# A change to a kernel

A Trainium2 kernel in Tile for eight cores. Each change is traced through the code before it is run; then its result is given, and at the end why.

## The inputs

From the reference program:

~~~python
D_MODEL = 1024
BATCH = 1
SEQ = 2048
DEPTH = 1
N_META = 16
D_MIX = D_MODEL
GLA_HEADS = 4
GLA_DK = D_MIX // 4 // GLA_HEADS
GLA_DV = D_MIX // 2 // GLA_HEADS
GLA_RANK = 16
GLA_TAU = 16.0
GLA_CHUNK = 64
GLA_PAD = GLA_CHUNK - N_META
SWA_HEADS = 8
SWA_KV_HEADS = 2
SWA_GROUP = SWA_HEADS // SWA_KV_HEADS
SWA_HD = D_MIX // 2 // SWA_HEADS
SWA_WINDOW = 128
SWA_BLOCK = 128
ROPE_DIM = SWA_HD // 4
ROPE_THETA = 500000.0
D_FF = 4 * D_MODEL
EPS = 1e-5
IN_SIZES = (GLA_HEADS * GLA_DK,
            GLA_HEADS * GLA_DK,
            GLA_HEADS * GLA_DV,
            GLA_HEADS * GLA_DV,
            GLA_RANK,
            SWA_HEADS * SWA_HD,
            SWA_KV_HEADS * SWA_HD,
            SWA_KV_HEADS * SWA_HD)
D_IN = sum(IN_SIZES)
kernel_name = "hybrid_gla_swa_sink_meta_layer"
_drawn_inputs = setup_float32
def setup_float32(seed: int = 0) -> dict:
    key = jax.random.key(0)
    ks = jax.random.split(key, 14)
    f32 = jnp.float32
    nrm = lambda k, shape, s: jax.random.normal(k, shape, f32) * s
    return {
        "x": nrm(ks[0], (BATCH, SEQ, D_MODEL), 1.0),
        "meta_tokens": nrm(ks[1], (N_META, D_MODEL), 1.0),
        "norm_mix_w": 1.0 + nrm(ks[2], (DEPTH, D_MODEL), 0.02),
        "w_in": nrm(ks[3], (DEPTH, D_MODEL, D_IN), D_MODEL ** -0.5),
        "w_gate_up": nrm(ks[4], (DEPTH, GLA_RANK, GLA_HEADS * GLA_DK), GLA_RANK ** -0.5),
        "b_gate": nrm(ks[5], (DEPTH, GLA_HEADS * GLA_DK), 0.1),
        "gla_norm_w": 1.0 + nrm(ks[6], (DEPTH, GLA_DV), 0.02),
        "sinks": nrm(ks[7], (DEPTH, SWA_HEADS), 1.0),
        "w_out": nrm(ks[8], (DEPTH, D_MIX, D_MODEL), D_MIX ** -0.5),
        "norm_ff_w": 1.0 + nrm(ks[9], (DEPTH, D_MODEL), 0.02),
        "w_ff1": nrm(ks[10], (DEPTH, D_MODEL, D_FF), D_MODEL ** -0.5),
        "w_ff2": nrm(ks[11], (DEPTH, D_FF, D_MODEL), D_FF ** -0.5),
        "final_norm_w": 1.0 + nrm(ks[12], (D_MODEL,), 0.02),
    }
def setup_float32(seed=0):
    import zlib
    import numpy as np
    out = dict(_drawn_inputs(seed))
    spreads = {}
    factors = {'norm_mix_w': 3.112,
     'b_gate': 2.82,
     'gla_norm_w': 6.356,
     'sinks': 64.0,
     'norm_ff_w': 10.108,
     'final_norm_w': 8.265}
    for name, (base, spread) in spreads.items():
        noise = np.random.default_rng([zlib.crc32(name.encode()), seed]).standard_normal(out[name].shape)
        drawn = base * np.exp(spread * noise) if base else spread * noise
        out[name] = __import__('jax').numpy.asarray(drawn.astype(out[name].dtype))
    for name, factor in factors.items():
        out[name] = (out[name] * factor).astype(out[name].dtype)
    return out
def setup_inputs():
    return {k: jnp.asarray(v).astype(jnp.bfloat16) for k, v in setup_float32(0).items()}
~~~

## The kernel

This version passes the check below. Parts that the changes do not touch are left out, as marked.

~~~python
import numpy as np
import ml_dtypes
import concourse.bass as bass
import concourse.tile as tile
from concourse import mybir
from concourse.libnrt import PhysicalAddress, get_dma_mask_from_physical, logical_to_physical_core_id
F32 = mybir.dt.float32
BF = mybir.dt.bfloat16
U16 = mybir.dt.uint16
ACT = mybir.ActivationFunctionType
ALU = mybir.AluOpType
AX = mybir.AxisListType
EPS = 1e-5
NEG = -1e30
GROUPS = [list(range(8))]
def input_shard_spec():
    return {}
def _consts():
    P = 128
    ar = np.arange(P)
    ident = np.eye(P)
    rot = np.zeros((P, P))
    for h in range(2):
        for d in range(8):
            rot[h * 64 + d + 8, h * 64 + d] = -1.0
            rot[h * 64 + d, h * 64 + d + 8] = 1.0
    e0 = np.zeros((P, P))
    e1 = np.zeros((P, P))
    for m in range(P):
        e0[m % 64, m] = 1.0
        e1[64 + m % 64, m] = 1.0
    rep = np.zeros((P, P))
    for h in range(8):
        for j in range(16):
            rep[j, h * 16 + j] = 1.0
    cmt = (ar[:, None] <= ar[None, :]).astype(float)
    tril = cmt.T.copy()
    vmm = np.zeros((P, 8))
    for h in range(8):
        vmm[h * 16:(h + 1) * 16, h] = 1.0
    parts = dict(cmt=cmt, rot=rot, e0=e0, e1=e1, rep=rep, tril=tril, vmm=vmm)
    offs, o = {}, 0
    for k, v in parts.items():
        offs[k] = (o, o + v.shape[1])
        o += v.shape[1]
    shared = np.concatenate(list(parts.values()), axis=1).astype(ml_dtypes.bfloat16)
    inv = 1.0 / (500000.0 ** (np.arange(0, 16, 2, dtype=np.float64) / 16))
    rope = np.zeros((8, P, 800))
    aux = np.zeros((8, P, 84), np.float32)
    for c in range(8):
        pos = np.concatenate([16 + 256 * c - 128 + np.arange(384), np.arange(16)]).astype(np.float64)
        ang = inv[:, None] * pos[None, :]
        cos = np.ones((64, 400))
# ... lines 54 to 56 left out
        rope[c] = np.concatenate([np.tile(cos, (2, 1)), np.tile(sin, (2, 1))], axis=1)
# ... lines 58 to 69 left out
def kernel(tc: tile.TileContext, ins: dict, outs: list) -> None:
# ... lines 71 to 77 left out
    NSH = shared_np.shape[1]
    x2 = ins["x"][0]
    w_in = ins["w_in"][0].rearrange("(k p) c -> p k c", p=128)
    w_out = ins["w_out"][0].rearrange("(k p) c -> p k c", p=128)
# ... lines 82 to 86 left out
    with ExitStack() as es:
        cp = es.enter_context(tc.tile_pool(name="cp", bufs=1))
        wk = es.enter_context(tc.tile_pool(name="wk", bufs=2))
        ps = es.enter_context(tc.tile_pool(name="ps", bufs=4, space=bass.MemoryType.PSUM))
        php = es.enter_context(tc.tile_pool(name="ph", bufs=1))
        wp = es.enter_context(tc.tile_pool(name="wp", bufs=1))
        dr = es.enter_context(tc.tile_pool(name="dr", bufs=1, space=bass.MemoryType.DRAM))
        def T(shape, dt=BF, name="t"):
            return cp.tile(shape, dt, name=name)
        def PH(off, shape, dt=BF, name="ph"):
            return php.tile(shape, dt, name=name, offset=off)
# ... lines 98 to 101 left out
        def W(shape, dt=BF, name="w", bufs=2):
            tag, bufs = tags.get(name, (name, bufs))
            return wk.tile(shape, dt, name=name, tag=tag, bufs=bufs)
        nb = dict(acc=2, tr=2, f=2, o=2)
        def PA(shape=(128, 512), dt=F32, name="pa", tag="acc"):
            return ps.tile(list(shape), dt, name=name, tag=tag, bufs=nb[tag])
        def PT(shape, dt=BF, name="pt", tag="tr"):
            return ps.tile(list(shape), dt, name=name, tag=tag, bufs=nb[tag])
        def PO(shape=(128, 512), dt=F32, name="po"):
            return ps.tile(list(shape), dt, name=name, tag="o", bufs=2)
        V, S, PE, G = nc.vector, nc.scalar, nc.tensor, nc.gpsimd
# ... lines 113 to 122 left out
        ident = T([128, 128], name="ident")
        nc.scalar.dma_start(out=ident[:], in_=ident_d[:, :])
        vec = T([32, 128], name="vec")
        vec2 = T([32, 128], name="vec2")
        wgu = T([128, 256], name="wgu")
# ... lines 128 to 136 left out
        def C(k):
            a, b = offs[k]
            return sh[:, a:b]
        wg = {}
        sizes = dict(b=(1536, 2064), a=(0, 512), d=(512, 1024), c=(2064, 2320), e=(1024, 1536))
        o = 0
        woff = {}
        for k, (lo, hi) in sizes.items():
            woff[k] = o
            o += 8 * (hi - lo) * 2
        hpid = (pid * 256 + 1920) % 2048
        rope = T([128, 800], name="rope")
        aux = T([128, 84], F32, name="aux")
        for k, (lo, hi) in sizes.items():
            t = wp.tile([128, 8, hi - lo], BF, name="win_" + k, offset=woff[k])
# ... lines 152 to 154 left out
            else:
                nc.sync.dma_start(out=t[:], in_=w_in[:, :, lo:hi])
            wg[k] = t
            if k == "d":
                nc.sync.dma_start(out=xhm[:, 0, :], in_=x2[bass.ds(hpid, 128), :])
                nc.sync.dma_start(out=aux[:], in_=aux_d[bass.ds(pid, 1)].rearrange("o p f -> (o p) f"))
                nc.sync.dma_start(out=rope[:], in_=rope_d[bass.ds(pid, 1)].rearrange("o p f -> (o p) f"))
            if k == "c":
                nc.sync.dma_start(out=sh[:], in_=shared_d[:, :])
                t, lo, hi = wb_late
                nc.sync.dma_start(out=t[:, :, 128:], in_=w_in[:, :, lo + 128:hi])
                snk = T([128, 8], name="snk")
                nc.sync.dma_start(out=snk[:], in_=ins["sinks"][0].partition_broadcast(128))
        wo = wp.tile([128, 8, 1024], BF, name="wo", offset=69888)
        for i in range(2):
            nc.sync.dma_start(out=wo[:, :, i * 512:(i + 1) * 512], in_=w_out[:, :, i * 512:(i + 1) * 512])
        fnw = T([128, 1024], name="fnw")
        w1t = []
        held = []
        for i in range(8):
            t = wp.tile([128, 8, 512], BF, name=f"w1_{i}", offset=37120 + i * 8192 if i < 4 else (i - 4) * 8192)
            d = nc.sync.dma_start(out=t[:], in_=w1[:, :, i * 512:(i + 1) * 512])
            w1t.append(t)
            if i:
                held.append(d.ins)
        held.append(nc.sync.dma_start(out=fnw[:], in_=ins["final_norm_w"][:].partition_broadcast(128)).ins)
        w2off = [86272, 90368, 32768] + [69888 + j * 4096 for j in range(4)] + [37120 + j * 4096 for j in range(8)] + [0]
        w2t = []
        for i in range(16):
            t = wp.tile([128, 2, 1024], BF, name=f"w2_{i}", offset=w2off[i])
# ... lines 185 to 187 left out
        d0 = T([128, 2, 272], name="d0")
# ... lines 189 to 194 left out
        G.memset(bdm[64:128, 128:256], 1.0)
        epst = T([128, 1], F32, name="epst")
        V.memset(epst[:], EPS)
        onet = T([128, 1], F32, name="onet")
        V.memset(onet[:], 1.0)
        def cols(v, name):
            pv_ = PT([128, 32])
            PE.transpose(pv_[:], v[:], ident[0:32, 0:32])
            t = T([128, 32], F32, name=name)
            V.tensor_copy(out=t[:], in_=pv_[:])
            return t
        vecT = cols(vec, "vecT")
        nwc, bg = vecT[:, 0:8], vecT[:, 8:10]
        def rstd_of(ss, n, dim, name, rows=128):
            l = W([128, n], F32, name=name + "l")
            S.activation(out=l[0:rows], in_=ss, func=ACT.Ln, scale=1.0 / dim, bias=epst[0:rows])
            r = W([128, n], F32, name=name + "r")
            S.activation(out=r[0:rows], in_=l[0:rows], func=ACT.Exp, scale=-0.5)
            return r
        def evac_scaled(dst, src, col):
            V.tensor_tensor(out=dst[:, 0:4], in0=src[:, 0:4, :], in1=col[:, 0:4, None].to_broadcast([128, 4, 128]), op=ALU.mult)
            for k in range(4, 8):
                S.activation(out=dst[:, k], in_=src[:, k, :], func=ACT.Copy, scale=col[:, k:k + 1])
        uT = PH(0, [128, 8, 512], name="uT")
        G.memset(uT[:, :, 400:512], 0.0)
        def load_norm(s):
            rows = 16 if s == 3 else 128
            sq = W([128, 1024], BF, name="sq")
            ss = W([128, 1], F32, name="ss")
            xs = (xhm[:, 0], xo[:, 0], xo[:, 1], xhm[0:16, 1])[s]
            if s >= 2:
                S.activation(out=sq[0:rows], in_=xs, func=ACT.Square, accum_out=ss[0:rows])
            else:
                V.scalar_tensor_tensor(out=sq[:], in0=xs, scalar=1.0, in1=xs, op0=ALU.mult, op1=ALU.mult, accum_out=ss[:])
            r = rstd_of(ss[0:rows], 1, 1024, "rx", rows)
            xn = W([128, 1024], BF, name="xn")
            V.tensor_scalar(out=xn[0:rows], in0=xs, scalar1=r[0:rows], scalar2=None, op0=ALU.mult)
            pt = PT([128, 8, rows], tag=("tr", "tr", "f", "o")[s])
            for k in range(8):
                PE.transpose(pt[:, k, :], xn[0:rows, k * 128:(k + 1) * 128], ident[0:rows, 0:rows])
            if s == 3:
                V.tensor_tensor(out=uT[:, :, 384:400], in0=pt[:], in1=nwc[:, :, None].to_broadcast([128, 8, 16]), op=ALU.mult)
            else:
                evac_scaled(uT[:, :, s * 128:(s + 1) * 128], pt, nwc)
        for s in (3, 1, 2):
            load_norm(s)
        def projT(w, c0, lo, hi, dst):
            for k in range(8):
                PE.matmul(dst, lhsT=w[:, k, c0:c0 + 128], rhs=uT[:, k, lo:hi], start=(k == 0), stop=(k == 7))
        def projN(w, c0, n, slot, dst):
            for k in range(8):
                PE.matmul(dst, lhsT=uT[:, k, slot * 128:(slot + 1) * 128], rhs=w[:, k, c0:c0 + n], start=(k == 0), stop=(k == 7))
        s16 = 1.0 / 16.0
        pl = PA([128, 272])
        projT(wg["b"], 0, 128, 400, pl[:])
        glr = T([128, 272], name="glr")
        S.copy(out=glr[:], in_=pl[:])
        zmin = PH(8192, [128, 2, 272], F32, name="zmin")
        zabs = PH(10368, [128, 2, 272], F32, name="zabs")
        for p in range(2):
            pz = PA([128, 272], tag=("f", "o")[p])
            PE.matmul(pz[:], lhsT=wgu[:, p * 128:(p + 1) * 128], rhs=glr[:], start=True, stop=True)
            S.activation(out=zabs[:, p, :], in_=pz[:], func=ACT.Abs, bias=bg[:, p:p + 1])
            V.tensor_scalar(out=zmin[:, p, :], in0=pz[:], scalar1=bg[:, p:p + 1], scalar2=0.0, op0=ALU.add, op1=ALU.min)
        S.activation(out=zabs[:], in_=zabs[:], func=ACT.Exp, scale=-1.0)
        S.activation(out=zabs[:], in_=zabs[:], func=ACT.Ln, bias=onet[:])
        V.tensor_tensor(out=zmin[:], in0=zmin[:], in1=zabs[:], op=ALU.subtract)
        B = T([128, 2, 272], F32, name="B")
        V.tensor_tensor_scan(out=B[:].rearrange("p a b -> p (a b)"), data0=d0[:].rearrange("p a b -> p (a b)"), data1=zmin[:].rearrange("p a b -> p (a b)"), initial=0.0, op0=ALU.mult, op1=ALU.add)
        Bo = B[:, :, 0:256]
        B4 = Bo.rearrange("p a (g c) -> p a g c", c=64)
        B2 = Bo.rearrange("p a (g c) -> p a g c", c=128)
        kT = T([128, 2, 272], name="kT")
        for p in range(2):
            pk = PA([128, 272], tag=("acc", "f")[p])
            projT(wg["a"], 256 + p * 128, 128, 400, pk[:])
            S.copy(out=kT[:, p, :], in_=pk[:])
        vt = T([128, 3, 512], name="vt")
        for i, slot in enumerate((1, 2, 3)):
            pv = PA(tag=("o", "acc", "f")[i])
            projN(wg["d"], 0, 512, slot, pv[:])
            (V.tensor_copy if i == 1 else S.copy)(out=vt[:, i, :], in_=pv[:])
        load_norm(0)
        vecT2 = cols(vec2, "vecT2")
        nfc, gnc = vecT2[:, 0:8], vecT2[:, 8:9]
        cos, sin = rope[:, 0:400], rope[:, 400:800]
        kd = PH(34912, [128, 2, 384], name="kd")
        G.memset(kd[:, :, 272:384], 0.0)
        kbd = T([128, 2, 2, 400], name="kbd")
        G.memset(kbd[:], 0.0)
        qbd = PH(32864, [128, 2, 4, 2, 64], name="qbd")
        G.memset(qbd[:], 0.0)
        bend = T([128, 2, 3], F32, name="bend")
        Ed = PH(20992, [128, 2, 272], BF, name="Ed")
        ebl = T([128, 2, 2], F32, name="ebl")
# ... lines 290 to 292 left out
        Sm = T([128, 2, 128], name="Sm")
        gath = PH(28672, [128, 8, 260], name="gath")
        def states():
            V.tensor_scalar(out=bend[:, :, 0:2], in0=B2[:, :, :, 127], scalar1=s16, scalar2=None, op0=ALU.mult)
            V.tensor_scalar(out=bend[:, :, 2:3], in0=B[:, :, 271:272], scalar1=s16, scalar2=None, op0=ALU.mult)
            ptk = PT([128, 6, 128])
            for p in range(2):
                for i, (lo, hi) in enumerate(((0, 128), (128, 256), (256, 272))):
                    S.activation(out=Ed[:, p, lo:hi], in_=B[:, p, lo:hi], func=ACT.Exp, scale=-s16, bias=bend[:, p, i:i + 1])
                V.tensor_tensor(out=kd[:, p, 0:272], in0=kT[:, p, :], in1=Ed[:, p, :], op=ALU.mult)
                for i in range(3):
                    PE.transpose(ptk[:, p * 3 + i, :], kd[:, p, i * 128:(i + 1) * 128], ident[:])
            S.activation(out=ebl[:], in_=bend[:, :, 0:2], func=ACT.Exp)
            yield
            gt32 = W([128, 2], F32, name="gt32")
            V.tensor_tensor(out=gt32[:], in0=B2[:, :, 0, 127], in1=B2[:, :, 1, 127], op=ALU.add)
            V.tensor_copy(out=pay[:, 256:258], in_=gt32[:])
            V.tensor_tensor(out=pay[:, 258:260], in0=gt32[:], in1=pay[:, 256:258], op=ALU.subtract)
            V.tensor_copy(out=kdn[:, 0:3], in_=ptk[:, 0:3])
            S.copy(out=kdn[:, 3:6], in_=ptk[:, 3:6])
# ... lines 313 to 330 left out
            for d in held:
                tc.add_manual_dep(d, last.ins.name, mybir.DependencyInfo(mybir.DependencyClass.Sync, mybir.DependencyReason.DATA), reason="exchange first")
            yield
            with tc.collective(replica_groups=GROUPS, shared_outs=[gath[:]], sems=1) as cc:
                (recv,) = cc.sems
                inc = cc.remote_dma_broadcast_einops(gath[:], pay[:], remote_sem=recv, repeat="R p f -> S p R f")
                cc.wait_inc(recv, inc, acquire=[gath[:]])
            pm_ = PA()
            for p in range(2):
                PE.matmul(pm_[:, p * 256:(p + 1) * 256], lhsT=kdn[:, p * 3 + 2, :], rhs=vt[:, 2, p * 256:(p + 1) * 256], start=True, stop=True)
            for h in range(2):
                r0, r1 = h * 64, h * 64 + 64
                S.copy(out=Sm[r0:r1], in_=pm_[r0:r1, :].rearrange("p (a c) -> p a c", a=2)[:, :, h * 128:(h + 1) * 128])
        kraw = T([128, 400], name="kraw")
        kr = T([128, 400], name="kr")
        sv = T([128, 4, 128], name="sv")
        dv = T([128, 2, 128], name="dv")
        def swa_kv():
            pk = PA([128, 400], tag="f")
            projT(wg["c"], 0, 0, 400, pk[:])
            S.copy(out=kraw[:], in_=pk[:])
            yield
            pv = PA([128, 4, 128], tag="o")
            for s_ in range(4):
                projN(wg["c"], 128, 128, s_, pv[:, s_, :])
            S.copy(out=sv[:], in_=pv[:])
            G.tensor_tensor(out=dv[:], in0=sv[:, 1:3, :], in1=sv[:, 0:2, :], op=ALU.subtract)
            yield
            prk = PA([128, 400], tag="f")
            PE.matmul(prk[:], lhsT=C("rot"), rhs=kraw[:], start=True, stop=True)
            t1 = W([128, 400], BF, name="kt1", bufs=1)
            V.tensor_tensor(out=t1[:], in0=prk[:], in1=sin, op=ALU.mult)
            G.tensor_tensor(out=kr[:], in0=kraw[:], in1=cos, op=ALU.mult)
            V.tensor_tensor(out=kr[:], in0=kr[:], in1=t1[:], op=ALU.add)
            yield
            for g in range(2):
                pe_ = PA([128, 400], tag=("o", "f")[g])
                PE.matmul(pe_[:], lhsT=C("e0") if g == 0 else C("e1"), rhs=kr[:], start=True, stop=True)
                V.tensor_copy(out=kbd[0:64, g, 0, :], in_=pe_[0:64, :])
                S.copy(out=kbd[64:128, g, 1, :], in_=pe_[64:128, :])
        qT = T([128, 2, 2, 128], name="qT")
        qr = T([128, 2, 4, 128], name="qr")
        def q_task(b):
            lo, hi = 128 + b * 128, 256 + b * 128
            pq = PA([128, 4, 128], tag=("f", "o")[b])
            for i in range(4):
                projT(wg["b"], 16 + i * 128, lo, hi, pq[:, i, :])
            yield
            qraw = W([128, 4, 128], BF, name="qraw")
            S.activation(out=qraw[:], in_=pq[:], func=ACT.Copy, scale=0.125)
            yield
            pq2 = PA([128, 2, 128], tag="o")
            for p in range(2):
                projT(wg["a"], p * 128, lo, hi, pq2[:, p, :])
            yield
            S.activation(out=qT[:, b], in_=pq2[:], func=ACT.Copy, scale=0.125)
            yield
            prq = PA([128, 4, 128], tag=("f", "o")[b])
            PE.matmul(prq[:], lhsT=C("rot"), rhs=qraw[:], start=True, stop=True)
            t2 = W([128, 4, 128], BF, name="qt2")
            G.tensor_tensor(out=t2[:], in0=qraw[:], in1=cos[:, None, lo:hi].to_broadcast([128, 4, 128]), op=ALU.mult)
            yield
            t1 = W([128, 4, 128], BF, name="qt1")
            V.tensor_tensor(out=t1[:], in0=prq[:], in1=sin[:, None, lo:hi].to_broadcast([128, 4, 128]), op=ALU.mult)
            V.tensor_tensor(out=qr[:, b], in0=t1[:], in1=t2[:], op=ALU.add)
        vbd = T([128, 8, 64], name="vbd")
        def meta_v():
            vmm = C("vmm")
            pvm = PA([128, 128], tag="f")
            PE.matmul(pvm[:], lhsT=C("rep"), rhs=sv[:, 3, :], start=True, stop=True)
            for g in range(2):
                V.tensor_tensor(
                    out=vbd[:, g * 4:(g + 1) * 4, :],
                    in0=pvm[:, None, g * 64:(g + 1) * 64].to_broadcast([128, 4, 64]),
                    in1=vmm[:, g * 4:(g + 1) * 4, None].to_broadcast([128, 4, 64]),
                    op=ALU.mult,
                )
            yield
# ... lines 409 to 415 left out
        cmt = C("cmt")
        ats = [None, None]
        def decays():
            V.tensor_tensor(out=Dm[:], in0=B4, in1=B4[:, :, :, 31:32].to_broadcast([128, 2, 4, 64]), op=ALU.subtract)
            cmd = W([128, 2, 2], F32, name="cmd")
            B22 = Bo.rearrange("p a (g i c) -> p a g i c", i=2, c=64)
            V.tensor_tensor(out=cmd[:], in0=B22[:, :, :, 1, 31], in1=B22[:, :, :, 0, 31], op=ALU.subtract)
            yield
            cm = T([128, 2, 2], F32, name="cm")
            S.activation(out=cm[:], in_=cmd[:], func=ACT.Exp, scale=s16)
            S.activation(out=Ek[:], in_=Dm[:], func=ACT.Exp, scale=-s16)
            S.activation(out=Eq[:], in_=Dm[:], func=ACT.Exp, scale=s16)
            S.activation(out=Eb[:], in_=Bo, func=ACT.Exp, scale=s16)
            yield
            kT4 = kT[:, :, 0:256].rearrange("p a (g c) -> p a g c", c=64)
            V.tensor_tensor(out=kk[:].rearrange("p a b h c -> p a (b h) c"), in0=kT4, in1=Ek[:], op=ALU.mult)
            for p in range(2):
                V.tensor_tensor(out=kk1[:, p, :, 0:64], in0=kk[:, p, :, 0, :], in1=cm[:, p, :, None].to_broadcast([128, 2, 64]), op=ALU.mult)
                G.tensor_copy(out=kk1[:, p, :, 64:128], in_=kk[:, p, :, 1, :])
        def intra(b):
            qTb = qT[:, b].rearrange("p a (g c) -> p a g c", c=64)
            for h in range(2):
                r0, r1 = h * 64, h * 64 + 64
                V.tensor_tensor(out=qbd[r0:r1, :, 2 * b:2 * b + 2, h, :], in0=qTb[r0:r1], in1=Eq[r0:r1, :, 2 * b:2 * b + 2], op=ALU.mult)
            V.tensor_tensor(out=q2[:, :, b * 128:(b + 1) * 128], in0=qT[:, b], in1=Eb[:, :, b * 128:(b + 1) * 128], op=ALU.mult)
            yield
            pa = PA([128, 4, 128], tag="o")
            for p in range(2):
                for i in range(2):
                    lhs = kk[:, p, b, :, :].rearrange("p h c -> p (h c)") if i == 0 else kk1[:, p, b, :]
                    PE.matmul(pa[:, 2 * p:2 * p + 2, i * 64:(i + 1) * 64], lhsT=lhs, rhs=qbd[:, p, b * 2 + i, :, :], start=True, stop=True)
            yield
            at = W([128, 4, 128], BF, name="at")
            ats[b] = at
            V.tensor_tensor(out=at[:], in0=pa[:], in1=cmt[:, None, :].to_broadcast([128, 4, 128]), op=ALU.mult)
        gates = [None, None]
        def out_gate(b):
            pr = PA(tag="f")
            projN(wg["e"], 0, 512, 1 + b, pr[:])
            yield
            e = W([128, 512], F32, name="sige")
            V.tensor_scalar(out=e[:], in0=pr[:], scalar1=-40.0, scalar2=None, op0=ALU.max)
            yield
            S.activation(out=e[:], in_=e[:], func=ACT.Exp, scale=-1.0)
            S.activation(out=e[:], in_=e[:], func=ACT.Ln, bias=onet[:])
            S.activation(out=e[:], in_=e[:], func=ACT.Exp, scale=-1.0)
            yield
            gates[b] = gt = T([128, 4, 128], name=f"gate{b}")
            V.tensor_tensor(out=gt[:].rearrange("p h c -> p (h c)"), in0=pr[:], in1=e[:], op=ALU.mult)
        tril = C("tril").bitcast(U16)
        oT = [T([128, 8, 128], name=f"oT{b}") for b in range(2)]
        def swa(b):
# ... lines 468 to 495 left out
            def exps(g):
                ptp[g] = PT([128, 4, 128])
                for h in range(4):
                    S.activation(out=pr[:, 4 * g + h, :], in_=sc[g][:, h, :], func=ACT.Exp, bias=nm[g][:, h:h + 1], accum_out=den[:, 4 * g + h:4 * g + h + 1])
                    PE.transpose(ptp[g][:, h, :], pr[:, 4 * g + h, 0:128], ident[:])
            def probsT(g):
                hs = slice(4 * g, 4 * g + 4)
                S.copy(out=pts[:, hs], in_=ptp[g][:])
                V.tensor_tensor(out=ptc[:, hs], in0=ptp[g][:], in1=cmt[:, None, :].to_broadcast([128, 4, 128]), op=ALU.mult)
# ... lines 505 to 583 left out
        def gla(b):
            st = Sin if b == 0 else Sb1
            po = PA(tag="o")
            for h in range(4):
                PE.matmul(po[:, h * 128:(h + 1) * 128], lhsT=ats[b][:, h, :], rhs=vt[:, b, h * 128:(h + 1) * 128], start=(h == 0), stop=False, skip_group_check=True)
            for p in range(2):
                PE.matmul(po[:, p * 256:(p + 1) * 256], lhsT=q2[:, p, b * 128:(b + 1) * 128], rhs=st[:, p, :], start=False, stop=(p == 1), skip_group_check=True)
            yield
            ss = W([128, 4], F32, name="gss")
            for h in range(4):
                sq = W([128, 128], BF, name="gsq")
                S.activation(out=sq[:], in_=po[:, h * 128:(h + 1) * 128], func=ACT.Square, accum_out=ss[:, h:h + 1])
            r = rstd_of(ss[:], 4, 128, "rg")
            yield
            og = W([128, 4, 128], BF, name="og")
            for h in range(4):
                V.scalar_tensor_tensor(out=og[:, h, :], in0=po[:, h * 128:(h + 1) * 128], scalar=r[:, h:h + 1], in1=gates[b][:, h, :], op0=ALU.mult, op1=ALU.mult)
            pto = PT([128, 4, 128])
            for i in range(4):
                PE.transpose(pto[:, i, :], og[:, i, :], ident[:])
            yield
            S.activation(out=oT[b][:, 0:4, :], in_=pto[:], func=ACT.Copy, scale=gnc)
        hres = [PH(28672 + b * 4096, [128, 1024], F32, name=f"hres{b}") for b in range(2)]
        fT = [PH(24576 + b * 2048, [128, 8, 128], name=f"fT{b}") for b in range(2)]
        def mix_out(b):
            ss = W([128, 2], F32, name="hss")
            ph = [PA(tag=("f", "acc")[b]) for _ in range(2)]
            def part(n, k0):
                for k in range(k0, k0 + 4):
                    PE.matmul(ph[n][:], lhsT=oT[b][:, k, :], rhs=wo[:, k, n * 512:(n + 1) * 512], start=(k == 0), stop=(k == 7))
            part(0, 0)
            part(1, 0)
            yield
            for n in range(2):
                part(n, 4)
                V.tensor_tensor(out=hres[b][:, n * 512:(n + 1) * 512], in0=ph[n][:], in1=xo[:, b, n * 512:(n + 1) * 512], op=ALU.add)
                sq = W([128, 512], BF, name="hsq")
                S.activation(out=sq[:], in_=hres[b][:, n * 512:(n + 1) * 512], func=ACT.Square, accum_out=ss[:, n:n + 1])
            yield
            st = W([128, 1], F32, name="hst")
            V.tensor_tensor(out=st[:], in0=ss[:, 0:1], in1=ss[:, 1:2], op=ALU.add)
            r = rstd_of(st[:], 1, 1024, "rh")
            fn = W([128, 1024], BF, name="fn")
            pt = PT([128, 8, 128])
            for n in range(2):
                V.tensor_scalar(out=fn[:, n * 512:(n + 1) * 512], in0=hres[b][:, n * 512:(n + 1) * 512], scalar1=r[:], scalar2=None, op0=ALU.mult)
                for k in range(4 * n, 4 * n + 4):
                    PE.transpose(pt[:, k, :], fn[:, k * 128:(k + 1) * 128], ident[:])
            evac_scaled(fT[b], pt, nfc)
        tasks = dict(st=states(), kv=swa_kv(), q0=q_task(0), q1=q_task(1), mv=meta_v(), de=decays(), i0=intra(0), i1=intra(1), g0=out_gate(0), g1=out_gate(1),
                     s0=swa(0), s1=swa(1), inc=incoming(), l0=gla(0), l1=gla(1), m0=mix_out(0), m1=mix_out(1))
        hT = [PH(b * 8192, [128, 32, 128], name=f"hT{b}") for b in range(2)]
        def ff1(b):
            for n4 in range(8):
                pf = PA([128, 4, 128], tag="f")
                for i in range(4):
                    for k in range(8):
                        PE.matmul(pf[:, i, :], lhsT=w1t[n4][:, k, i * 128:(i + 1) * 128], rhs=fT[b][:, k, :], start=(k == 0), stop=(k == 7))
                rl = PH(16384 + (n4 % 2) * 2048, [128, 4, 128], F32, name=f"rl{b}_{n4}")
                S.activation(out=rl[:], in_=pf[:], func=ACT.Relu)
                V.tensor_tensor(out=hT[b][:, n4 * 4:n4 * 4 + 4, :], in0=rl[:], in1=rl[:], op=ALU.mult)
                yield
        tasks["f0"] = ff1(0)
        tasks["f1"] = ff1(1)
        SCRIPT = """
            st st kv st de st kv st kv de de q0 q0 kv q0 q0 q0 q0 mv s0 i0 s0 i0 i0 s0 g0 s0 g1 s0 inc s0
            g0 g1 s0 g0 s0 g1 inc inc inc inc g0 g1 l0 q1 s0 l0 q1 s0 l0 q1 l0 inc q1 m0 q1 m0 q1 i1
            s1 m0 s1 i1 f0 s1 i1 f0 l1 s1 f0 s1 l1 f0 s1 f0 s1 l1 f0 s1 l1 f0 s1 s1 f0 m1 m1 m1
        """ + "f1 " * 8
        with tc.manual_schedule(engines={mybir.EngineType.PE, mybir.EngineType.Activation, mybir.EngineType.DVE}):
            for name in SCRIPT.split():
                next(tasks[name], None)
            for t_ in tasks.values():
                for _ in t_:
                    raise AssertionError("a task is not finished by SCRIPT")
        engs = [mybir.EngineType.Pool, mybir.EngineType.SP]
        rows = out[0].rearrange("(r s p) d -> r s p d", s=2, p=128)
        rv = [wp.tile([128, 7, 1024], BF, name=f"rv{b}", offset=4096 + b * 14336) for b in range(2)]
        with tc.collective(replica_groups=GROUPS, shared_outs=[rv[0][:], rv[1][:]], sems=8) as cc:
            for b in range(2):
# ... lines 664 to 672 left out
                for n, k in order:
                    lo, hi = cuts[n]
                    PE.matmul(yps[n][:, 0:hi - lo], lhsT=hT[b][:, k, :], rhs=w2t[k // 2][:, k % 2, lo:hi], start=(k == 0), stop=(k == 31))
                ss = W([128, 4], F32, name="yss")
                for n, (lo, hi) in enumerate(cuts):
                    V.tensor_tensor(out=hres[b][:, lo:hi], in0=yps[n][:, 0:hi - lo], in1=hres[b][:, lo:hi], op=ALU.add)
                    sq = W([128, 512], BF, name="hsq")
                    S.activation(out=sq[:, 0:hi - lo], in_=hres[b][:, lo:hi], func=ACT.Square, accum_out=ss[:, n:n + 1])
                    V.tensor_tensor(out=hres[b][:, lo:hi], in0=hres[b][:, lo:hi], in1=fnw[:, lo:hi], op=ALU.mult)
                    if n:
                        V.tensor_tensor(out=ss[:, n:n + 1], in0=ss[:, n - 1:n], in1=ss[:, n:n + 1], op=ALU.add)
                r = rstd_of(ss[:, len(cuts) - 1:len(cuts)], 1, 1024, "rh")
                V.tensor_scalar(out=y[:, 0:640], in0=hres[b][:, 0:640], scalar1=r[:], scalar2=None, op0=ALU.mult)
                S.activation(out=y[:, 640:1024], in_=hres[b][:, 640:1024], func=ACT.Copy, scale=r[:])
                for arm in tc.SwitchCoreId(engs):
                    me, lg0 = arm.logical % 8, arm.logical - arm.logical % 8
# ... lines 689 to 713 left out
~~~

## The check

Each version is built for the chip and then run in the instruction-level simulator with its race detector on. The run must end, and the outputs must be finite and agree with the reference within bounds. A version can fail by a data race, a semaphore race, a deadlock, NaN or inf, wrong values, a read of memory that it has not written, or a refusal by the build. The simulator fills memory that was never written with NaN and refuses most reads of bytes that still belong to an earlier tile. Tile gives a tile its slot at its first write; tiles of one tag take their slots in the order in which the code first writes them, while other ready work may be reordered; a deadlock over slots is found when the kernel is built.

## Change 1, to the kernel above

~~~diff
--- before.py
+++ after.py
@@ -24,11 +24,7 @@
         for d in range(8):
             rot[h * 64 + d + 8, h * 64 + d] = -1.0
             rot[h * 64 + d, h * 64 + d + 8] = 1.0
-    e0 = np.zeros((P, P))
-    e1 = np.zeros((P, P))
-    for m in range(P):
-        e0[m % 64, m] = 1.0
-        e1[64 + m % 64, m] = 1.0
+    swap = np.roll(np.eye(P), 64, axis=1)
     rep = np.zeros((P, P))
     for h in range(8):
         for j in range(16):
@@ -38,7 +34,7 @@
     vmm = np.zeros((P, 8))
     for h in range(8):
         vmm[h * 16:(h + 1) * 16, h] = 1.0
-    parts = dict(cmt=cmt, rot=rot, e0=e0, e1=e1, rep=rep, tril=tril, vmm=vmm)
+    parts = dict(cmt=cmt, rot=rot, swap=swap, rep=rep, tril=tril, vmm=vmm)
     offs, o = {}, 0
     for k, v in parts.items():
         offs[k] = (o, o + v.shape[1])
@@ -139,6 +135,7 @@
             return sh[:, a:b]
         wg = {}
         sizes = dict(b=(1536, 2064), a=(0, 512), d=(512, 1024), c=(2064, 2320), e=(1024, 1536))
+        held = []
         o = 0
         woff = {}
         for k, (lo, hi) in sizes.items():
@@ -158,25 +155,25 @@
             if k == "d":
                 nc.sync.dma_start(out=xhm[:, 0, :], in_=x2[bass.ds(hpid, 128), :])
                 nc.sync.dma_start(out=aux[:], in_=aux_d[bass.ds(pid, 1)].rearrange("o p f -> (o p) f"))
+                t, lo, hi = wb_late
+                nc.sync.dma_start(out=t[:, :, 128:], in_=w_in[:, :, lo + 128:hi])
                 nc.sync.dma_start(out=rope[:], in_=rope_d[bass.ds(pid, 1)].rearrange("o p f -> (o p) f"))
             if k == "c":
                 nc.sync.dma_start(out=sh[:], in_=shared_d[:, :])
-                t, lo, hi = wb_late
-                nc.sync.dma_start(out=t[:, :, 128:], in_=w_in[:, :, lo + 128:hi])
                 snk = T([128, 8], name="snk")
                 nc.sync.dma_start(out=snk[:], in_=ins["sinks"][0].partition_broadcast(128))
         wo = wp.tile([128, 8, 1024], BF, name="wo", offset=69888)
         for i in range(2):
-            nc.sync.dma_start(out=wo[:, :, i * 512:(i + 1) * 512], in_=w_out[:, :, i * 512:(i + 1) * 512])
+            d = nc.sync.dma_start(out=wo[:, :, i * 512:(i + 1) * 512], in_=w_out[:, :, i * 512:(i + 1) * 512])
+            if i:
+                held.append(d.ins)
         fnw = T([128, 1024], name="fnw")
         w1t = []
-        held = []
         for i in range(8):
             t = wp.tile([128, 8, 512], BF, name=f"w1_{i}", offset=37120 + i * 8192 if i < 4 else (i - 4) * 8192)
             d = nc.sync.dma_start(out=t[:], in_=w1[:, :, i * 512:(i + 1) * 512])
             w1t.append(t)
-            if i:
-                held.append(d.ins)
+            held.append(d.ins)
         held.append(nc.sync.dma_start(out=fnw[:], in_=ins["final_norm_w"][:].partition_broadcast(128)).ins)
         w2off = [86272, 90368, 32768] + [69888 + j * 4096 for j in range(4)] + [37120 + j * 4096 for j in range(8)] + [0]
         w2t = []
@@ -197,6 +194,8 @@
         V.memset(epst[:], EPS)
         onet = T([128, 1], F32, name="onet")
         V.memset(onet[:], 1.0)
+        pwc = T([128, 1], F32, name="pwc")
+        G.memset(pwc[:], -1.0)
         def cols(v, name):
             pv_ = PT([128, 32])
             PE.transpose(pv_[:], v[:], ident[0:32, 0:32])
@@ -204,40 +203,42 @@
             V.tensor_copy(out=t[:], in_=pv_[:])
             return t
         vecT = cols(vec, "vecT")
+        vecT2 = cols(vec2, "vecT2")
         nwc, bg = vecT[:, 0:8], vecT[:, 8:10]
-        def rstd_of(ss, n, dim, name, rows=128):
+        nfc, gnc = vecT2[:, 0:8], vecT2[:, 8:9]
+        def rstd_of(ms, n, name, rows=128):
             l = W([128, n], F32, name=name + "l")
-            S.activation(out=l[0:rows], in_=ss, func=ACT.Ln, scale=1.0 / dim, bias=epst[0:rows])
+            S.activation(out=l[0:rows], in_=ms, func=ACT.Ln, bias=epst[0:rows])
             r = W([128, n], F32, name=name + "r")
             S.activation(out=r[0:rows], in_=l[0:rows], func=ACT.Exp, scale=-0.5)
             return r
-        def evac_scaled(dst, src, col):
-            V.tensor_tensor(out=dst[:, 0:4], in0=src[:, 0:4, :], in1=col[:, 0:4, None].to_broadcast([128, 4, 128]), op=ALU.mult)
-            for k in range(4, 8):
-                S.activation(out=dst[:, k], in_=src[:, k, :], func=ACT.Copy, scale=col[:, k:k + 1])
+        def transposed(dst, src, rows, col, tgs):
+            cut = 5
+            pt = [PT([128, cut, rows], tag=tgs[0]), PT([128, 8 - cut, rows], tag=tgs[1])]
+            for k in range(8):
+                PE.transpose(pt[k >= cut][:, k % cut, :], src[0:rows, k * 128:(k + 1) * 128], ident[0:rows, 0:rows])
+            yield
+            V.tensor_tensor(out=dst[:, 0:cut], in0=pt[0][:], in1=col[:, 0:cut, None].to_broadcast([128, cut, rows]), op=ALU.mult)
+            for k in range(cut, 8):
+                S.activation(out=dst[:, k], in_=pt[1][:, k - cut, :], func=ACT.Copy, scale=col[:, k:k + 1])
         uT = PH(0, [128, 8, 512], name="uT")
         G.memset(uT[:, :, 400:512], 0.0)
         def load_norm(s):
             rows = 16 if s == 3 else 128
-            sq = W([128, 1024], BF, name="sq")
-            ss = W([128, 1], F32, name="ss")
+            sq = W([128, 1024], BF, name="sq", bufs=2)
+            ss = W([128, 1], F32, name="ss", bufs=4)
             xs = (xhm[:, 0], xo[:, 0], xo[:, 1], xhm[0:16, 1])[s]
-            if s >= 2:
-                S.activation(out=sq[0:rows], in_=xs, func=ACT.Square, accum_out=ss[0:rows])
+            if s in (1, 3):
+                S.activation(out=sq[0:rows], in_=xs, func=ACT.Square, scale=1 / 32, accum_out=ss[0:rows])
             else:
-                V.scalar_tensor_tensor(out=sq[:], in0=xs, scalar=1.0, in1=xs, op0=ALU.mult, op1=ALU.mult, accum_out=ss[:])
-            r = rstd_of(ss[0:rows], 1, 1024, "rx", rows)
+                V.scalar_tensor_tensor(out=sq[:], in0=xs, scalar=1 / 1024, in1=xs, op0=ALU.mult, op1=ALU.mult, accum_out=ss[:])
+            yield
+            r = rstd_of(ss[0:rows], 1, "rx", rows)
+            yield
             xn = W([128, 1024], BF, name="xn")
             V.tensor_scalar(out=xn[0:rows], in0=xs, scalar1=r[0:rows], scalar2=None, op0=ALU.mult)
-            pt = PT([128, 8, rows], tag=("tr", "tr", "f", "o")[s])
-            for k in range(8):
-                PE.transpose(pt[:, k, :], xn[0:rows, k * 128:(k + 1) * 128], ident[0:rows, 0:rows])
-            if s == 3:
-                V.tensor_tensor(out=uT[:, :, 384:400], in0=pt[:], in1=nwc[:, :, None].to_broadcast([128, 8, 16]), op=ALU.mult)
-            else:
-                evac_scaled(uT[:, :, s * 128:(s + 1) * 128], pt, nwc)
-        for s in (3, 1, 2):
-            load_norm(s)
+            dst = uT[:, :, s * 128:s * 128 + rows]
+            yield from transposed(dst, xn, rows, nwc, (("f", "tr"), ("acc", "tr"), ("o", "f"), ("acc", "tr"))[s])
         def projT(w, c0, lo, hi, dst):
             for k in range(8):
                 PE.matmul(dst, lhsT=w[:, k, c0:c0 + 128], rhs=uT[:, k, lo:hi], start=(k == 0), stop=(k == 7))
@@ -245,38 +246,45 @@
             for k in range(8):
                 PE.matmul(dst, lhsT=uT[:, k, slot * 128:(slot + 1) * 128], rhs=w[:, k, c0:c0 + n], start=(k == 0), stop=(k == 7))
         s16 = 1.0 / 16.0
-        pl = PA([128, 272])
-        projT(wg["b"], 0, 128, 400, pl[:])
         glr = T([128, 272], name="glr")
-        S.copy(out=glr[:], in_=pl[:])
         zmin = PH(8192, [128, 2, 272], F32, name="zmin")
         zabs = PH(10368, [128, 2, 272], F32, name="zabs")
-        for p in range(2):
-            pz = PA([128, 272], tag=("f", "o")[p])
-            PE.matmul(pz[:], lhsT=wgu[:, p * 128:(p + 1) * 128], rhs=glr[:], start=True, stop=True)
-            S.activation(out=zabs[:, p, :], in_=pz[:], func=ACT.Abs, bias=bg[:, p:p + 1])
-            V.tensor_scalar(out=zmin[:, p, :], in0=pz[:], scalar1=bg[:, p:p + 1], scalar2=0.0, op0=ALU.add, op1=ALU.min)
-        S.activation(out=zabs[:], in_=zabs[:], func=ACT.Exp, scale=-1.0)
-        S.activation(out=zabs[:], in_=zabs[:], func=ACT.Ln, bias=onet[:])
-        V.tensor_tensor(out=zmin[:], in0=zmin[:], in1=zabs[:], op=ALU.subtract)
         B = T([128, 2, 272], F32, name="B")
-        V.tensor_tensor_scan(out=B[:].rearrange("p a b -> p (a b)"), data0=d0[:].rearrange("p a b -> p (a b)"), data1=zmin[:].rearrange("p a b -> p (a b)"), initial=0.0, op0=ALU.mult, op1=ALU.add)
+        def gates_task():
+            pl = PA([128, 272])
+            projT(wg["b"], 0, 128, 400, pl[:])
+            S.copy(out=glr[:], in_=pl[:])
+            yield
+            pz = [PA([128, 272], tag=("f", "o")[p]) for p in range(2)]
+            for p in range(2):
+                PE.matmul(pz[p][:], lhsT=wgu[:, p * 128:(p + 1) * 128], rhs=glr[:], start=True, stop=True)
+                S.activation(out=zabs[:, p, :], in_=pz[p][:], func=ACT.Abs, bias=bg[:, p:p + 1])
+            S.activation(out=zabs[:], in_=zabs[:], func=ACT.Exp, scale=-1.0)
+            S.activation(out=zabs[:], in_=zabs[:], func=ACT.Ln, bias=onet[:])
+            for p in range(2):
+                V.tensor_scalar(out=zmin[:, p, :], in0=pz[p][:], scalar1=bg[:, p:p + 1], scalar2=0.0, op0=ALU.add, op1=ALU.min)
+            yield
+            V.tensor_tensor(out=zmin[:], in0=zmin[:], in1=zabs[:], op=ALU.subtract)
+            V.tensor_tensor_scan(out=B[:].rearrange("p a b -> p (a b)"), data0=d0[:].rearrange("p a b -> p (a b)"), data1=zmin[:].rearrange("p a b -> p (a b)"), initial=0.0, op0=ALU.mult, op1=ALU.add)
         Bo = B[:, :, 0:256]
         B4 = Bo.rearrange("p a (g c) -> p a g c", c=64)
         B2 = Bo.rearrange("p a (g c) -> p a g c", c=128)
         kT = T([128, 2, 272], name="kT")
-        for p in range(2):
-            pk = PA([128, 272], tag=("acc", "f")[p])
-            projT(wg["a"], 256 + p * 128, 128, 400, pk[:])
-            S.copy(out=kT[:, p, :], in_=pk[:])
         vt = T([128, 3, 512], name="vt")
-        for i, slot in enumerate((1, 2, 3)):
-            pv = PA(tag=("o", "acc", "f")[i])
-            projN(wg["d"], 0, 512, slot, pv[:])
-            (V.tensor_copy if i == 1 else S.copy)(out=vt[:, i, :], in_=pv[:])
-        load_norm(0)
-        vecT2 = cols(vec2, "vecT2")
-        nfc, gnc = vecT2[:, 0:8], vecT2[:, 8:9]
+        def gk_task():
+            for p in range(2):
+                pk = PA([128, 272], tag=("acc", "f")[p])
+                projT(wg["a"], 256 + p * 128, 128, 400, pk[:])
+                yield
+                V.tensor_copy(out=kT[:, p, :], in_=pk[:])
+                yield
+        def gv_task():
+            for i, slot in enumerate((1, 2, 3)):
+                pv = PA(tag=("o", "acc", "f")[i])
+                projN(wg["d"], 0, 512, slot, pv[:])
+                yield
+                (V.tensor_copy if i == 1 else S.copy)(out=vt[:, i, :], in_=pv[:])
+                yield
         cos, sin = rope[:, 0:400], rope[:, 400:800]
         kd = PH(34912, [128, 2, 384], name="kd")
         G.memset(kd[:, :, 272:384], 0.0)
@@ -295,14 +303,16 @@
         def states():
             V.tensor_scalar(out=bend[:, :, 0:2], in0=B2[:, :, :, 127], scalar1=s16, scalar2=None, op0=ALU.mult)
             V.tensor_scalar(out=bend[:, :, 2:3], in0=B[:, :, 271:272], scalar1=s16, scalar2=None, op0=ALU.mult)
-            ptk = PT([128, 6, 128])
             for p in range(2):
                 for i, (lo, hi) in enumerate(((0, 128), (128, 256), (256, 272))):
                     S.activation(out=Ed[:, p, lo:hi], in_=B[:, p, lo:hi], func=ACT.Exp, scale=-s16, bias=bend[:, p, i:i + 1])
+            S.activation(out=ebl[:], in_=bend[:, :, 0:2], func=ACT.Exp)
+            yield
+            ptk = PT([128, 6, 128])
+            for p in range(2):
                 V.tensor_tensor(out=kd[:, p, 0:272], in0=kT[:, p, :], in1=Ed[:, p, :], op=ALU.mult)
                 for i in range(3):
                     PE.transpose(ptk[:, p * 3 + i, :], kd[:, p, i * 128:(i + 1) * 128], ident[:])
-            S.activation(out=ebl[:], in_=bend[:, :, 0:2], func=ACT.Exp)
             yield
             gt32 = W([128, 2], F32, name="gt32")
             V.tensor_tensor(out=gt32[:], in0=B2[:, :, 0, 127], in1=B2[:, :, 1, 127], op=ALU.add)
@@ -345,29 +355,33 @@
         kr = T([128, 400], name="kr")
         sv = T([128, 4, 128], name="sv")
         dv = T([128, 2, 128], name="dv")
-        def swa_kv():
+        def swa_k():
             pk = PA([128, 400], tag="f")
             projT(wg["c"], 0, 0, 400, pk[:])
             S.copy(out=kraw[:], in_=pk[:])
-            yield
-            pv = PA([128, 4, 128], tag="o")
-            for s_ in range(4):
-                projN(wg["c"], 128, 128, s_, pv[:, s_, :])
-            S.copy(out=sv[:], in_=pv[:])
-            G.tensor_tensor(out=dv[:], in0=sv[:, 1:3, :], in1=sv[:, 0:2, :], op=ALU.subtract)
+            G.tensor_tensor(out=kr[:], in0=kraw[:], in1=cos, op=ALU.mult)
             yield
             prk = PA([128, 400], tag="f")
             PE.matmul(prk[:], lhsT=C("rot"), rhs=kraw[:], start=True, stop=True)
             t1 = W([128, 400], BF, name="kt1", bufs=1)
             V.tensor_tensor(out=t1[:], in0=prk[:], in1=sin, op=ALU.mult)
-            G.tensor_tensor(out=kr[:], in0=kraw[:], in1=cos, op=ALU.mult)
             V.tensor_tensor(out=kr[:], in0=kr[:], in1=t1[:], op=ALU.add)
             yield
+            psw = PA([128, 400], tag="f")
+            PE.matmul(psw[:], lhsT=C("swap"), rhs=kr[:], start=True, stop=True)
             for g in range(2):
-                pe_ = PA([128, 400], tag=("o", "f")[g])
-                PE.matmul(pe_[:], lhsT=C("e0") if g == 0 else C("e1"), rhs=kr[:], start=True, stop=True)
-                V.tensor_copy(out=kbd[0:64, g, 0, :], in_=pe_[0:64, :])
-                S.copy(out=kbd[64:128, g, 1, :], in_=pe_[64:128, :])
+                G.tensor_copy(out=kbd[g * 64:g * 64 + 64, g, g, :], in_=kr[g * 64:g * 64 + 64, :])
+            S.copy(out=kbd[64:128, 0, 1, :], in_=psw[64:128, :])
+            V.tensor_copy(out=kbd[0:64, 1, 0, :], in_=psw[0:64, :])
+        def swa_v():
+            pv = PA([128, 4, 128], tag="o")
+            for s_ in range(4):
+                projN(wg["c"], 128, 128, s_, pv[:, s_, :])
+                if s_ == 1:
+                    yield
+            yield
+            S.copy(out=sv[:], in_=pv[:])
+            G.tensor_tensor(out=dv[:], in0=sv[:, 1:3, :], in1=sv[:, 0:2, :], op=ALU.subtract)
         qT = T([128, 2, 2, 128], name="qT")
         qr = T([128, 2, 4, 128], name="qr")
         def q_task(b):
@@ -375,7 +389,8 @@
             pq = PA([128, 4, 128], tag=("f", "o")[b])
             for i in range(4):
                 projT(wg["b"], 16 + i * 128, lo, hi, pq[:, i, :])
-            yield
+                if i == 1:
+                    yield
             qraw = W([128, 4, 128], BF, name="qraw")
             S.activation(out=qraw[:], in_=pq[:], func=ACT.Copy, scale=0.125)
             yield
@@ -456,12 +471,12 @@
             e = W([128, 512], F32, name="sige")
             V.tensor_scalar(out=e[:], in0=pr[:], scalar1=-40.0, scalar2=None, op0=ALU.max)
             yield
-            S.activation(out=e[:], in_=e[:], func=ACT.Exp, scale=-1.0)
-            S.activation(out=e[:], in_=e[:], func=ACT.Ln, bias=onet[:])
-            S.activation(out=e[:], in_=e[:], func=ACT.Exp, scale=-1.0)
-            yield
+            t = PH(24576 + b * 2048, [128, 512], F32, name=f"sigt{b}")
+            S.activation(out=t[:], in_=e[:], func=ACT.Exp, scale=-1.0)
+            G.tensor_scalar(out=t[:], in0=t[:], scalar1=1.0, scalar2=None, op0=ALU.add)
+            G.tensor_tensor(out=t[:], in0=t[:], in1=pwc[:, 0:1].to_broadcast([128, 512]), op=ALU.pow)
             gates[b] = gt = T([128, 4, 128], name=f"gate{b}")
-            V.tensor_tensor(out=gt[:].rearrange("p h c -> p (h c)"), in0=pr[:], in1=e[:], op=ALU.mult)
+            G.tensor_tensor(out=gt[:].rearrange("p h c -> p (h c)"), in0=e[:], in1=t[:], op=ALU.mult)
         tril = C("tril").bitcast(U16)
         oT = [T([128, 8, 128], name=f"oT{b}") for b in range(2)]
         def swa(b):
@@ -592,8 +607,8 @@
             ss = W([128, 4], F32, name="gss")
             for h in range(4):
                 sq = W([128, 128], BF, name="gsq")
-                S.activation(out=sq[:], in_=po[:, h * 128:(h + 1) * 128], func=ACT.Square, accum_out=ss[:, h:h + 1])
-            r = rstd_of(ss[:], 4, 128, "rg")
+                S.activation(out=sq[:], in_=po[:, h * 128:(h + 1) * 128], func=ACT.Square, scale=128 ** -0.5, accum_out=ss[:, h:h + 1])
+            r = rstd_of(ss[:], 4, "rg")
             yield
             og = W([128, 4, 128], BF, name="og")
             for h in range(4):
@@ -618,19 +633,16 @@
                 part(n, 4)
                 V.tensor_tensor(out=hres[b][:, n * 512:(n + 1) * 512], in0=ph[n][:], in1=xo[:, b, n * 512:(n + 1) * 512], op=ALU.add)
                 sq = W([128, 512], BF, name="hsq")
-                S.activation(out=sq[:], in_=hres[b][:, n * 512:(n + 1) * 512], func=ACT.Square, accum_out=ss[:, n:n + 1])
+                S.activation(out=sq[:], in_=hres[b][:, n * 512:(n + 1) * 512], func=ACT.Square, scale=1 / 32, accum_out=ss[:, n:n + 1])
             yield
             st = W([128, 1], F32, name="hst")
             V.tensor_tensor(out=st[:], in0=ss[:, 0:1], in1=ss[:, 1:2], op=ALU.add)
-            r = rstd_of(st[:], 1, 1024, "rh")
+            r = rstd_of(st[:], 1, "rh")
             fn = W([128, 1024], BF, name="fn")
-            pt = PT([128, 8, 128])
             for n in range(2):
                 V.tensor_scalar(out=fn[:, n * 512:(n + 1) * 512], in0=hres[b][:, n * 512:(n + 1) * 512], scalar1=r[:], scalar2=None, op0=ALU.mult)
-                for k in range(4 * n, 4 * n + 4):
-                    PE.transpose(pt[:, k, :], fn[:, k * 128:(k + 1) * 128], ident[:])
-            evac_scaled(fT[b], pt, nfc)
-        tasks = dict(st=states(), kv=swa_kv(), q0=q_task(0), q1=q_task(1), mv=meta_v(), de=decays(), i0=intra(0), i1=intra(1), g0=out_gate(0), g1=out_gate(1),
+            yield from transposed(fT[b], fn, 128, nfc, ("tr", "tr"))
+        tasks = dict(x0=load_norm(0), x1=load_norm(1), x2=load_norm(2), x3=load_norm(3), ga=gates_task(), gk=gk_task(), gv=gv_task(), st=states(), kv=swa_k(), sv=swa_v(), q0=q_task(0), q1=q_task(1), mv=meta_v(), de=decays(), i0=intra(0), i1=intra(1), g0=out_gate(0), g1=out_gate(1),
                      s0=swa(0), s1=swa(1), inc=incoming(), l0=gla(0), l1=gla(1), m0=mix_out(0), m1=mix_out(1))
         hT = [PH(b * 8192, [128, 32, 128], name=f"hT{b}") for b in range(2)]
         def ff1(b):
@@ -646,16 +658,19 @@
         tasks["f0"] = ff1(0)
         tasks["f1"] = ff1(1)
         SCRIPT = """
-            st st kv st de st kv st kv de de q0 q0 kv q0 q0 q0 q0 mv s0 i0 s0 i0 i0 s0 g0 s0 g1 s0 inc s0
-            g0 g1 s0 g0 s0 g1 inc inc inc inc g0 g1 l0 q1 s0 l0 q1 s0 l0 q1 l0 inc q1 m0 q1 m0 q1 i1
-            s1 m0 s1 i1 f0 s1 i1 f0 l1 s1 f0 s1 l1 f0 s1 f0 s1 l1 f0 s1 l1 f0 s1 s1 f0 m1 m1 m1
+            x3 x1 x2 x1 x1 x3 x3 x2 x1 x2 x3 x2
+            ga ga gk gk gk gk x0 gv ga x0 gv gv st x0 gv gv st gv q0 st x0 st q0 kv st st
+            q0 q0 q0 kv sv q0 kv sv sv de de s0 mv de
+            i0 s0 s0 i0 g0 s0 s0 i0 inc g0 s0 g0 s0 s0 g1 inc s0 inc inc inc l0 s0 inc s0 l0 l0 l0 g1 m0
+            q1 q1 m0 q1 q1 g1 q1 m0 q1 i1
+            m0 s1 s1 i1 f0 s1 i1 f0 s1 l1 f0 s1 l1 f0 s1 f0 s1 l1 f0 s1 l1 f0 s1 s1 f0 m1 m1 m1 m1
         """ + "f1 " * 8
         with tc.manual_schedule(engines={mybir.EngineType.PE, mybir.EngineType.Activation, mybir.EngineType.DVE}):
             for name in SCRIPT.split():
                 next(tasks[name], None)
-            for t_ in tasks.values():
+            for name, t_ in tasks.items():
                 for _ in t_:
-                    raise AssertionError("a task is not finished by SCRIPT")
+                    raise AssertionError(name)
         engs = [mybir.EngineType.Pool, mybir.EngineType.SP]
         rows = out[0].rearrange("(r s p) d -> r s p d", s=2, p=128)
         rv = [wp.tile([128, 7, 1024], BF, name=f"rv{b}", offset=4096 + b * 14336) for b in range(2)]
@@ -677,11 +692,11 @@
                 for n, (lo, hi) in enumerate(cuts):
                     V.tensor_tensor(out=hres[b][:, lo:hi], in0=yps[n][:, 0:hi - lo], in1=hres[b][:, lo:hi], op=ALU.add)
                     sq = W([128, 512], BF, name="hsq")
-                    S.activation(out=sq[:, 0:hi - lo], in_=hres[b][:, lo:hi], func=ACT.Square, accum_out=ss[:, n:n + 1])
+                    S.activation(out=sq[:, 0:hi - lo], in_=hres[b][:, lo:hi], func=ACT.Square, scale=1 / 32, accum_out=ss[:, n:n + 1])
                     V.tensor_tensor(out=hres[b][:, lo:hi], in0=hres[b][:, lo:hi], in1=fnw[:, lo:hi], op=ALU.mult)
                     if n:
                         V.tensor_tensor(out=ss[:, n:n + 1], in0=ss[:, n - 1:n], in1=ss[:, n:n + 1], op=ALU.add)
-                r = rstd_of(ss[:, len(cuts) - 1:len(cuts)], 1, 1024, "rh")
+                r = rstd_of(ss[:, len(cuts) - 1:len(cuts)], 1, "rh")
                 V.tensor_scalar(out=y[:, 0:640], in0=hres[b][:, 0:640], scalar1=r[:], scalar2=None, op0=ALU.mult)
                 S.activation(out=y[:, 640:1024], in_=hres[b][:, 640:1024], func=ACT.Copy, scale=r[:])
                 for arm in tc.SwitchCoreId(engs):
~~~

### Trace

1. Inventory of the diff, in order.
- `_consts`: `e0`, `e1` out, `swap` in. `sh` is 128 columns narrower and offsets come from `offs`.
- `held` moves up. The `wb_late` DMA moves to `k == "d"`. The second `wo` half and `w1_0` join `held`.
- `pwc` [128,1] F32. `vecT2` moves up.
- `rstd_of` loses `dim`; the Square scales change. `evac_scaled` becomes `transposed` (two PSUM tiles).
- `load_norm`, gate, k and v projections become tasks.
- `states` gains a yield. `swa_kv` splits in two. `q_task` moves a yield.
- `out_gate` uses `sigt{b}` at PH 24576 + 2048b and Pool `pow`.
- `SCRIPT` is rewritten.

2. Is `swap` right? `np.roll(np.eye(P), 64, axis=1)` puts row k's one at column (k+64)%128, so psw[m] = kr[(m+64)%128]. Old `e0` at m=64..127 gave kr[m-64]; psw[64:128] is kr[0:64]. Old `e1` at m=0..63 gave kr[64+m]; psw[0:64] is that. The two remaining blocks, kbd[0:64,0,0] and kbd[64:128,1,1], are straight copies of kr. All four match. The Pool copies touch SBUF only; PSUM is read by S and V.

3. DMA order. `wb_late` is unpacked at k="d", the third key; its assignment is in omitted lines, but the tuple concerns "b", the first key. `wg[k] = t` runs before `t` is rebound. Can a held DMA block the exchange? Every win block, aux, rope, sh and snk is issued before the second `wo` half, and only `mix_out` reads `wo`, after the exchange. w1_0 at 37120 starts where the win blocks end (8448+8192+8192+4096+8192 = 37120). No cycle in the printed lines.

4. Scales. (x/32)² sums to Σx²/1024; `scalar=1 / 1024` gives x/1024·x; `128 ** -0.5` gives x²/128. Each printed call of `rstd_of` now lacks `dim`. The final norm also has `scale=1 / 32`, and its partial sums add. Values agree.

5. `transposed` shapes. cut=5: k=0..4 go to pt[0] at 0..4, k=5,6,7 to pt[1] at 0,1,2. Tile bytes are 5·128·2 = 1280 and 768, each within a 2 KiB bank. For s=3, rows=16, dst is uT[:, :, 384:400]. Evacuation reads pt[1][:, k-5]. V and S read different banks. The tags total 2+2+2+2 = 8 banks, unchanged.

6. First script line: `x3 x1 x2 x1 x1 x3 x3 x2 x1 x2 x3 x2`. Each task appears four times and has three yields. `ss` is written three times before x1 reads its own; `bufs=4` covers that unless `tags` overrides it in an omitted line. `rxr`: x1, x3, x2; x1's is read at entry 5, before x2's is written at entry 8. `xn`: x1, x3, x2; x1's transposes are issued before x2's. PSUM: x1 takes acc and tr, x3 acc and tr, x2 o and f. The two `cols` tiles are already read, so tr is free. Nothing stalls in a circle.

7. Second line. ga1 takes acc after x1's evacuation; ga2 takes f and o; gk takes acc, then f. x0's third step takes f, gv5 takes the other f, gv6 copies it out, then q0#1 writes `pq` in f. Is a slot free? x0's f tile is not evacuated until x0#4, but gv's was freed by gv6. Even if x0's slot were wanted, neither x0#4's V instruction nor any ahead of it on V depends on q0, so no cycle forms.

8. Are reads after writes in the order? ga3 scans B before st1; gk's copies finish before st2 reads kT; x0#4 writes uT[0:128] before kv1 reads 0:400 and sv reads slot 0. gv6 writes vt[2] before the `pm_` matmul. Slot 3 reads uT to 512, and the memset covers 400:512.

9. Counts. ga 3, gv 6, gk 4 (the remaining resume after its last yield ends at once), st 6 against the old 5 plus one yield, kv 3, sv 3, q0 6, q1 6, de 3, i0 3, g0 3, g1 3, inc 6, l0 4, m0 4, m1 4, l1 4. s0 has 11 against the old 10; the extra is absorbed by the default of `next`. s1 keeps 10. No assertion fires on the printed parts.

10. Middle of the script. `pq` and `pv` pause between closed matmul groups, so no open group has its bits cleared by a later start. g1#1 holds an f bank until g1#2, which precedes m0#1, which needs two f tiles. Between m0#1 and m0#2, q1 uses only o. m0#3 holds both tr banks until m0#4; q1#6 and i1#1 use no tr. i0#2 holds an o bank across s0#4 and s0#5, longer than before; the tags in `swa` are left out, so this stays a small residual risk.

11. `out_gate`. e = max(pr, -40); t = exp(-e) ≤ e^40, about 2.4e17, finite in F32. t becomes 1+t, then its power -1, then e·t: silu, with a negligible value at the clamp. `pwc` is written by the Pool memset first, and Tile orders it. Every Pool operand is in SBUF. The Trainium skill does not say whether Pool takes `pow`, and nothing printed refuses it.

12. Is PH 24576..28672 free? sigt is 2048 bytes, exactly the size of `fT{b}`. Printed neighbours: Ed ends at 22080, gath starts at 28672. sigt0's last read, in g0#3, precedes fT0's write in m0#4; sigt1's precedes fT1's in m1. An omitted tile (Eb, kk, q2 placements) could sit there and still be live, notably under sigt1, since g1#3 runs before i1 and l1. fT0, written in m0#4, shows that the first half had to be free by then; the second half is not shown. The offsets are omitted, so no fault is established.

13. swa_k's early Pool product reads kraw after the S copy and cos after rope's DMA, and the V add follows both it and t1. gla reads gates[b] after g0#3 or g1#3, now written by Pool and ordered by Tile.

14. Weighing: no printed line breaks. The riskiest new access is the `sigt{b}` write over the region of `fT{b}`; the script closes the printed part by running g0 and g1 to completion before m0#4 and m1. Remaining doubt lies in hidden offsets, hidden PSUM tags of `swa` (a build deadlock) and the Pool power. The forecast is a pass.

Verdict before the run: it passes the check (chance of passing: 77 in 100).

### Result

The version passed the check.

## Why change 1 passed

A near version deadlocked:

~~~text
concourse.bass_interp.DeadlockException: Deadlock detected!
Tile pt_461 (needed by I-463, InstMatmult from kernel.py::315) is waiting for a slot of tag 'tr' of pool 'ps' (bufs=2); all of that tag's slots are held by pt_441, pt_442.
If the tiles on a line above must be live at the same time, raise bufs= for their tag or give some of them another tag.
Core 0, ins I-171, InstDMACopy from kernel.py::167 deadlocked waiting for instruction I-537, InstTensorScalarPtr from kernel.py::333 to complete in instruction I-171
Core 0, ins I-174, InstDMACopy from kernel.py::174 deadlocked waiting for instruction I-537, InstTensorScalarPtr from kernel.py::333 to complete in instruction I-174
[cut]
~~~

From that version to this one:

~~~diff
--- before.py
+++ after.py
@@ -239,5 +239,5 @@
             V.tensor_scalar(out=xn[0:rows], in0=xs, scalar1=r[0:rows], scalar2=None, op0=ALU.mult)
             dst = uT[:, :, s * 128:s * 128 + rows]
-            yield from transposed(dst, xn, rows, nwc, (("tr", "tr"), ("acc", "tr"), ("o", "f"), ("acc", "tr"))[s])
+            yield from transposed(dst, xn, rows, nwc, (("f", "tr"), ("acc", "tr"), ("o", "f"), ("acc", "tr"))[s])
         def projT(w, c0, lo, hi, dst):
             for k in range(8):
@@ -662,6 +662,6 @@
             ga ga gk gk gk gk x0 gv ga x0 gv gv st x0 gv gv st gv q0 st x0 st q0 kv st st
             q0 q0 q0 kv sv q0 kv sv sv de de s0 mv de
-            i0 s0 s0 i0 g0 s0 s0 i0 inc g0 s0 g0 s0 s0 g1 inc s0 inc inc inc l0 s0 inc s0 l0 l0 l0 m0
-            q1 q1 m0 q1 q1 g1 g1 q1 m0 q1 i1
+            i0 s0 s0 i0 g0 s0 s0 i0 inc g0 s0 g0 s0 s0 g1 inc s0 inc inc inc l0 s0 inc s0 l0 l0 l0 g1 m0
+            q1 q1 m0 q1 q1 g1 q1 m0 q1 i1
             m0 s1 s1 i1 f0 s1 i1 f0 s1 l1 f0 s1 l1 f0 s1 f0 s1 l1 f0 s1 l1 f0 s1 s1 f0 m1 m1 m1 m1
         """ + "f1 " * 8
~~~

The order most exposed was the one around `ptk = PT([128, 6, 128])`. The script issues x0#3, st#2, st#3, x0#4. x0#3 fills two PSUM tiles that only x0#4 evacuates. st#2's transposes need a `tr` slot. st#3 issues `V.tensor_copy(out=kdn[:, 0:3], in_=ptk[:, 0:3])` on the Vector engine ahead of x0#4. The tag tuple entry `("f", "tr")` leaves one of the two `tr` slots for `ptk`. gv#6 frees an `f` slot before q0#1.

The near version had `("tr", "tr")`. Its message says `pt_461` waits while `pt_441`, `pt_442` hold tag `tr`. Counted from the diff's hunk headers, `kernel.py::315` is the transpose into `ptk`. Before x0#4, the only two `tr` tiles written and not yet evacuated are x0's pair. The Vector copy and `S.copy(out=kdn[:, 3:6], in_=ptk[:, 3:6])` in st#3 then wait for `ptk`, and x0#4's evacuations behind them, on V and on S, cannot run. The held DMAs named are most likely a consequence, through the manual dependency on the exchange.

The other hunk puts g1#2 before m0#1. In the near order g1's `pr` keeps one of two `f` slots while m0#1 needs both, and m0#2's Vector adds precede the freeing `max`. That looks like a second cycle. The printed message does not name it, and it was not run separately.

The rule, slots per tag against fixed engine order, comes from the code and message.

The trace in hindsight. Step 7 decided it: "x0 holds one, `ptk` the other", though it does not spell out that st#3's Vector copy precedes x0#4. Step 10 closes the `f` pressure: g1#2 "precedes m0#1, which needs two f tiles". The script counts recount correctly, including st 6, q0 6, inc 6 and s0 11. Steps 3, 9, 10 and 12 lean partly on left-out lines: `wb_late`, the yields and PSUM tags of `swa`, and the `PH` offsets near 24576. The pass settles for the checker that none of these broke and that the build accepts Pool `pow`. It settles nothing about the chip.

To carry over. When a change re-tags PSUM tiles or reorders tasks on engines with a manual schedule, check for each tag that the instruction freeing a slot does not sit behind one on its own engine that waits for the tile needing that slot.
